# A change to a kernel

A Trainium2 kernel in Tile. Each change is traced through the code before it is run; then its result is given, and at the end why.

## The inputs

From the reference program:

~~~python
D_MODEL = 1024
BATCH = 1
SEQ = 512
DEPTH = 1
CHUNK = 64
EPS = 1e-6
D_A = D_MODEL
CONV_A = 3
D_B = D_MODEL
LRU_HEADS = 16
LRU_BW = D_B // LRU_HEADS
CONV_B = 4
LRU_C = 8.0
D_C = D_MODEL
RWKV_HEAD = 64
RWKV_HEADS = D_C // RWKV_HEAD
R_W = 64
R_A = 64
R_V = 32
R_G = 128
LNX_EPS = RWKV_HEAD * 1e-5
D_FF = 4 * D_MODEL
N_BRANCH = 3
COLS_A = 3 * D_A
COLS_B = 2 * D_B
COLS_GATE = N_BRANCH * D_MODEL
COLS_C = 3 * D_C + R_W + R_A + R_G
N_IN = COLS_A + COLS_B + COLS_GATE + COLS_C
DEPTH_2 = 2
GRID_W = 64
Q_BLOCK = 128
ROPE_THETA = 10000.0
MLA_HEADS = 8
MLA_Q_LORA = 512
MLA_KV_LORA = 256
MLA_NOPE = 64
MLA_ROPE = 32
MLA_V = 64
GQA_Q_HEADS = 8
GQA_KV_HEADS = 2
GQA_HEAD_DIM = 64
DIFF_HEADS = 8
DIFF_QK = 64
DIFF_V = 2 * DIFF_QK
REL_BUCKETS = 32
REL_MAX_DIST = 128
MOE_GROUPS = 4
MOE_EXPERTS_PER_GROUP = 8
MOE_EXPERTS = MOE_GROUPS * MOE_EXPERTS_PER_GROUP
MOE_TOP_K = 2
MOE_HIDDEN = 512
MOE_BLOCK = 128
AB_IN = sum(AB_SPLITS)
C_OUT = DIFF_HEADS * DIFF_V
def setup_inputs(seed=0):
    out = dict(first_inputs(seed))
    for name, value in second_inputs(seed + 1).items():
        if name != "x":
            out[name + "_2"] = value
    return out
def setup_inputs(seed=0):
    import zlib
    import numpy as np
    out = dict(_drawn_inputs(seed))
    spreads = {}
    factors = {'merge_b': 8.0,
     'lru_conv_b': 5.93,
     'lru_ba': 8.0,
     'lru_bi': 8.0,
     'rwkv_w2': 8.0,
     'rwkv_a0': 3.889,
     'rwkv_a2': 3.914,
     'rwkv_kk': 3.74,
     'rwkv_ka': 3.554,
     'rwkv_lnx_g': 3.142,
     'rwkv_lnx_b': 8.0,
     'norm_mix_2': 8.0,
     'norm_ffn_2': 4.076,
     'ab_q_a_norm_2': 8.0,
     'ab_w_qb_2': 3.135,
     'ab_kv_a_norm_2': 8.0,
     'ab_mla_qn_2': 8.0,
     'ab_mla_kn_2': 8.0,
     'ab_gqa_qn_2': 8.0,
     'ab_gqa_kn_2': 8.0,
     'c_qn_2': 8.0,
     'c_kn_2': 8.0,
     'c_lam_q1_2': 6.641,
     'c_lam_k1_2': 3.791,
     'c_lam_q2_2': 5.016,
     'c_lam_k2_2': 200.0,
     'c_subln_2': 8.0,
     'moe_b_group_2': 5.707,
     'moe_b_expert_2': 7.805}
    for name, (base, spread) in spreads.items():
        noise = np.random.default_rng([zlib.crc32(name.encode()), seed]).standard_normal(out[name].shape)
        drawn = base * np.exp(spread * noise) if base else spread * noise
        out[name] = __import__('jax').numpy.asarray(drawn.astype(out[name].dtype))
    for name, factor in factors.items():
        out[name] = (out[name] * factor).astype(out[name].dtype)
    return out
~~~

## The kernel

This version passes the check below. Parts that the changes do not touch are left out, as marked.

~~~python
import math
from contextlib import ExitStack
import numpy as np
import concourse.bass as bass
import concourse.tile as tile
from concourse import mybir
F32 = mybir.dt.float32
F32R = mybir.dt.float32r
I32 = mybir.dt.int32
AF = mybir.ActivationFunctionType
ALU = mybir.AluOpType
AX = mybir.AxisListType
PSUM = bass.MemoryType.PSUM
DRAM = bass.MemoryType.DRAM
P = 128
# ... lines 16 to 18 left out
L = 32
FIRST_ORDER = [(n[0], int(n[1])) for n in "a0 r0 r1 a1 r2 r3 a2 c0 c1 r4 r5 a3 a4 c2 c3 r6 r7 a5 c4 c5 a6 a7 c6 c7".split()]
NCH = T // L
# ... lines 22 to 35 left out
def lay_out_first(i):
# ... lines 37 to 52 left out
    for j in range(NJ):
        for o in (base, base + D, base + 2 * D, D, 2 * D, 0, 3 * D, 4 * D, 5 * D, 6 * D, 7 * D):
            order.append(np.arange(o + j * P, o + (j + 1) * P))
    win = np.stack([np.ascontiguousarray(w_in[:, o]).reshape(NJ, P, P).transpose(1, 0, 2).reshape(P, D) for o in order])
    bd = []
    for n in ("lru_wa", "lru_wi"):
# ... lines 59 to 63 left out
        bd.append(b)
# ... lines 65 to 74 left out
def shape_constants():
    ident = np.eye(P, dtype=np.float32)
# ... lines 77 to 79 left out
    s, t = np.meshgrid(np.arange(L), np.arange(L), indexing="ij")
    m = np.concatenate([(s < t), (s <= t)], axis=1).astype(np.float32)
    mask = np.tile(m, (4, 1))
    reset = np.zeros((P, NCH, L + 1), np.float32)
    reset[:, :, 0] = 1
    return dict(ident=ident, blk=blk, mask=mask, reset=reset.reshape(P, -1))
class Ctx:
    pass
def split3(nc, hi, lo, full, eng_lo=None):
    nc.scalar.activation(hi, full, AF.Copy)
# ... lines 90 to 111 left out
def weights(nc, K):
    while len(K.got) < 2 and K.plan:
# ... lines 114 to 124 left out
        K.got.append((wh, wl))
# ... lines 126 to 128 left out
def to_channels(nc, K, ps, xn, k):
    pt = ps.tile([P, T], F32, tag="mm", name="pt")
    for b in range(4):
        nc.tensor.transpose(pt[:, b * P:(b + 1) * P], xn[:, b, k * P:(k + 1) * P], K.ident)
    return pt
def channels(nc, K, ps, xn, gain, shift=None):
    for k in range(NJ):
        pt = to_channels(nc, K, ps, xn, k)
        if shift is None:
            nc.scalar.activation(K.hh[:, k], pt, AF.Copy, scale=gain(k))
# ... lines 139 to 144 left out
def first_block(tc, K, d, stage=9, dbg=None):
# ... lines 146 to 149 left out
    pool2 = lambda name, bufs=1, **k: es2.enter_context(tc.tile_pool(name=name, bufs=bufs, **k))
    cst = pool2("cst1")
    ps = pool2("ps1", 3, space=PSUM)
    psx = pool2("psx1", 2, space=PSUM)
# ... lines 154 to 165 left out
    mask = load([P, 2 * L], d["mask"], "mask", eng=nc.scalar)
    reset = load([P, NCH * (L + 1)], d["reset"], "reset", eng=nc.scalar)
    ident = K.ident
# ... lines 169 to 179 left out
    rk = pool2("rk", 4)
# ... lines 181 to 224 left out
    nc.vector.scalar_tensor_tensor(cen, blk, -1.0 / 64, ident, op0=ALU.mult, op1=ALU.add)
# ... lines 226 to 248 left out
    def side(g, wait=0):
        sides.append([g, wait])
    def shift(out, src, mu, om):
        nc.scalar.activation(out, src, AF.Copy, scale=om)
# ... lines 253 to 255 left out
    shift(xwa, o, mul[:, 0:1], oml[:, 0:1])
    nc.scalar.activation(xwa[:64], xwa[:64], AF.Tanh)
    xg = cst.tile([P, T], F32, name="xg")
    o = dense(1, "xg")
    shift(xg, o, mul[:, 1:2], oml[:, 1:2])
    nc.scalar.activation(xg, xg, AF.Tanh, scale=0.5)
    nc.vector.tensor_scalar(xg, xg, 0.5, 0.5, op0=ALU.mult, op1=ALU.add)
    NB = 2
    vz = [cst.tile([P, NCH, NB, 64], F32, name=f"vz{i}") for i in range(2)]
    psr = psc.tile([P, 2, NB, 64], F32, name="psr")
    nc.vector.memset(psr, 0.0)
    mt = {}
    m_t = {}
    def wtile(name, n=T):
        return tp.tile([P, n], F32, tag="t", name=name, bufs=K.nt)
    def wpart(src, name):
        t = tp.tile([P, src.shape[-1]], F32, tag="wj" + name, name=name)
        nc.scalar.dma_start(t, src)
        return t
    def head_sums(sq, w, c, op):
        a = psx.tile([P, 4, 2], F32, tag="x", name="hsum")
        for b in range(4):
            nc.tensor.matmul(a[:, b], sq[:, b * P:(b + 1) * P], w, start=True, stop=True)
        r = K.small.tile([P, 4, 2], F32, tag="hr", name="hr")
        nc.vector.tensor_scalar(r, a, c, None, op0=op)
        nc.gpsimd.tensor_tensor(r, r, K.mhalf.unsqueeze(1).to_broadcast([P, 4, 2]), op=ALU.pow)
        nc.vector.tensor_copy(sq.rearrange("p (c l) -> p c l", l=64),
                              r.rearrange("p b h -> p (b h)").unsqueeze(2).to_broadcast([P, 8, 64]))
        return sq
    def head_turn(rb):
        o = psx.tile([P, T], F32, tag="x", name="hrb")
        for b in range(4):
            nc.tensor.transpose(o[:, b * P:(b + 1) * P], rb[:, b * P:(b + 1) * P], ident)
        return o
    def rkv(j, st):
        jj = j % NB
        i0 = 2 + 11 * j
        t_ = {}
        def mixed(n, q):
            o = dense(i0 + q, n)
            t_[n] = wtile(n + "s")
            shift(t_[n], o, V("mu_" + n, j), DV("ommu_" + n, j))
        z = psx.tile([P, T], F32, tag="x", name="z")
        w2a2 = wpart(d["w2a2"][:, j * P:(j + 1) * P], "w2a2")
        nc.tensor.matmul(z, w2a2[:64], xwa[:64], start=True, stop=True)
        th = wtile("th")
        nc.scalar.activation(th, z, AF.Tanh, scale=0.5, bias=DV("hrwkv_w0", j))
        az = psx.tile([P, T], F32, tag="x", name="az")
        nc.tensor.matmul(az, w2a2[64:], xwa[64:], start=True, stop=True, tile_position=(64, 0))
        ta = wtile("ta")
        nc.scalar.activation(ta, az, AF.Tanh, scale=0.5, bias=DV("hrwkv_a0", j))
        mixed("k", 1)
        ks = t_["k"]
        sq = wtile("sq")
        nc.scalar.activation(sq, ks, AF.Square, scale=V("rwkv_kk", j))
        wc = rk.tile([P, NCH, L + 1], F32, tag="wc", name="wc", bufs=1)
        wi = rk.tile([P, NCH, L + 1], F32, tag="wi", name="wi", bufs=1)
        f2 = lambda t: t.rearrange("p c l -> p (c l)")
        y3 = th.rearrange("p (c l) -> p c l", l=L)
        q = wc[:, :, 1:]
        nc.gpsimd.memset(wc[:, :, 0:1], 0.0)
        nc.gpsimd.tensor_scalar(th, th, -0.5 * EC, -0.5 * EC, op0=ALU.mult, op1=ALU.add)
        nc.vector.scalar_tensor_tensor(q, y3, EXPC[4] / EXPC[5], y3, op0=ALU.add, op1=ALU.mult)
        for n in (3, 2, 1, 0):
            nc.vector.scalar_tensor_tensor(q, q, EXPC[n] / EXPC[5], y3, op0=ALU.add, op1=ALU.mult)
        nc.vector.tensor_scalar(q, q, EXPC[5], 1.0, op0=ALU.mult, op1=ALU.add)
        mixed("r", 0)
        rs = t_["r"]
        rb = head_sums(sq, blk2, 1e-24, ALU.max)
        nc.vector.tensor_tensor_scan(f2(wc), f2(wc), reset, 0.0, op0=ALU.mult, op1=ALU.add)
        nc.vector.reciprocal(wi, wc)
        nc.gpsimd.tensor_copy(st["wl"][:, jj], wc[:, :, L:L + 1].rearrange("p c l -> p (c l)"))
        kp = wtile("kp")
        nc.gpsimd.tensor_scalar(kp, ta, DV("hrwkv_ka", j), DV("1rwkv_ka", j), op0=ALU.mult, op1=ALU.add)
        nc.vector.tensor_tensor(kp, kp, ks, op=ALU.mult)
        nc.gpsimd.tensor_scalar(ta, ta, 0.5, 0.5, op0=ALU.mult, op1=ALU.add)
        mixed("v", 2)
        vs = t_["v"]
        def rest():
            rn = head_turn(rb)
# ... lines 336 to 345 stand in the diff
            nc.vector.scalar_tensor_tensor(kp, kp, V("rwkv_rk", j), rs, op0=ALU.mult, op1=ALU.mult)
            yield 4
            bo = psx.tile([P, T], F32, tag="x", name="bo")
            nc.tensor.matmul(bo, blk, kp, start=True, stop=True)
            bv = rk.tile([P, T], F32, tag="bv", name="bv")
            nc.vector.tensor_tensor(bv, bo, vs, op=ALU.mult)
            MT = rk.tile([P, NCH, 2 * L], F32, tag="MT", name="MT")
            BK = rk.tile([P, NCH, 64], F32, tag="BK", name="BK")
            for hb in range(2):
                if hb:
                    yield
                pm = psx.tile([P, 8, 2 * L], F32, tag="x", name="pm")
                for c8 in range(8):
                    if c8 == 4:
                        yield
                    c = hb * 8 + c8
# ... lines 362 to 368 stand in the diff
                q = slice(64 * h, 64 * h + L)
                nc.sync.dma_start(st["ad"][jj, h].rearrange("c s t -> s c t"), MT[q, :, 0:L])
            yield
            for hb in range(2):
                if hb:
                    yield
                pb = psx.tile([P, 8, 64], F32, tag="x", name="pb")
                for c8 in range(8):
                    if c8 == 4:
                        yield
                    c = hb * 8 + c8
                    for h in range(2):
                        q = slice(64 * h, 64 * h + 64)
                        nc.tensor.matmul(pb[q, c8], bk[q, c].rearrange("p a l -> p (a l)"), ident[q, q], start=True, stop=True,
                                         tile_position=(64 * h, 64 * h))
                nc.scalar.activation(BK[:, hb * 8:hb * 8 + 8], pb, AF.Copy)
            yield
            for hb in range(2):
                if hb:
                    yield
                pb = psx.tile([P, 8, 64], F32, tag="x", name="pvt")
                for c8 in range(8):
                    if c8 == 4:
                        yield
                    c = hb * 8 + c8
                    for h in range(2):
                        q = slice(64 * h, 64 * h + 64)
                        o = slice(64 * h + 32, 64 * h + 64)
                        nc.tensor.matmul(pb[o, c8], vs[q, c * L:(c + 1) * L], cen[q, q], start=True, stop=True,
                                         tile_position=(64 * h, 64 * h + 32))
                for h in range(2):
# ... lines 400 to 432 stand in the diff
            st["BK"].append(BK)
            st["bv"].append(bv)
        def then():
            yield from rest()
            if jj == NB - 1:
                side(batch(j // NB))
        side(then())
    def solve(st):
        n = NB * 2 * NCH
        at = tp.tile([n, L, L], F32, tag="at", name="at", bufs=1)
        xt = tp.tile([n, L, L], F32, tag="xt", name="xt", bufs=1)
        tm = tp.tile([n, L * L // 4 + 16], F32, tag="tm", name="tm", bufs=1)
        nc.sync.dma_start(at, st["ad"].rearrange("j h c s t -> (j h c) s t"))
        nc.gpsimd.memset(xt, 0.0)
        nc.gpsimd.memset(xt.rearrange("p s t -> p (s t)")[:, 0:L * L:L + 1], 1.0)
        for t in range(L - 1, 0, -1):
            w = L - t
            m = tm[:, :t * w].rearrange("p (s c) -> p s c", c=w)
            nc.vector.tensor_tensor(m, at[:, 0:t, t:t + 1].to_broadcast([n, t, w]),
                                    xt[:, t:t + 1, t:].to_broadcast([n, t, w]), op=ALU.mult)
# ... lines 453 to 494 stand in the diff
        ys = [psx.tile([P, T], F32, tag="y", name="y") for _ in range(NB)]
        heads = [(jj, h, slice(64 * h, 64 * h + 64)) for jj in range(NB) for h in range(2)]
        for c in range(NCH):
            uv = Vz[:, c]
            if c:
                for jj, h, q in heads:
                    nc.tensor.matmul(psr[64 * h:64 * h + 32, 0, jj], st["MT"][jj][q, c, 0:L], u0[q, jj], start=True, stop=True,
                                     tile_position=(64 * h, 64 * h))
                uv = tp.tile([P, NB, 64], F32, tag="uv", name="uv")
                nc.vector.tensor_tensor(uv, psr[:, 0], Vz[:, c], op=ALU.add)
            if c < NCH - 1:
                for jj, h, q in heads:
                    nc.tensor.matmul(psr[q, 1, jj], st["BK"][jj][q, c], uv[q, jj], start=True, stop=True,
                                     tile_position=(64 * h, 64 * h))
                un = tp.tile([P, NB, 64], F32, tag="un", name="un")
                wl = st["wl"][:, :, c:c + 1].to_broadcast([P, NB, 64])
                if c:
                    nc.vector.tensor_tensor(un, psr[:, 1], u0, op=ALU.add)
                    nc.vector.tensor_tensor(un, un, wl, op=ALU.mult)
                else:
                    nc.vector.tensor_tensor(un, psr[:, 1], wl, op=ALU.mult)
# ... lines 516 to 522 stand in the diff
    gc, m_d = {}, set()
    def rwkv_out(j, st, y):
        ysb = wtile("ysb")
        nc.scalar.activation(ysb, y, AF.Copy)
        sq = wtile("sq")
        nc.scalar.activation(sq, ysb, AF.Square)
        yield 2
        rb = head_sums(sq, blk2m, 64 * 1e-5, ALU.add)
        yield 4
        rn = head_turn(rb)
        nc.vector.tensor_tensor(ysb, ysb, rn, op=ALU.mult)
        nc.gpsimd.tensor_scalar(ysb, ysb, V("rwkv_lnx_g", j), V("rwkv_lnx_b", j), op0=ALU.mult, op1=ALU.add)
        nc.gpsimd.tensor_tensor(ysb, ysb, st["bv"][j % NB], op=ALU.add)
        gg = psx.tile([P, T], F32, tag="x", name="gg")
        nc.tensor.matmul(gg, wpart(d["g2"][:, j * P:(j + 1) * P], "g2"), xg, start=True, stop=True)
        nc.vector.tensor_tensor(ysb, ysb, gg, op=ALU.mult)
        yield
        while j not in m_d:
            yield
        m_ = reload_m(j)
        while j not in gc:
            yield
        nc.vector.scalar_tensor_tensor(ysb, gc.pop(j), 1.0, ysb, op0=ALU.add, op1=ALU.mult)
        nc.gpsimd.tensor_tensor(m_, m_, ysb, op=ALU.add)
        m_t[j] = m_
        if j < NJ - 2:
            nc.sync.dma_start(dm[j], m_)
    dm = K.dram.tile([NJ, P, T], F32, name="dm")
    def reload_m(j):
        m_ = wtile("m")
        nc.sync.dma_start(m_, dm[j])
        return m_
    def gate(o, j, n):
        t = wtile("gt" + n)
        nc.scalar.activation(t, o, AF.Tanh, scale=0.5, bias=DV("hmerge_b" + n, j))
        return t
    def lru(j, u, r_):
        lru_w = tp.tile([P, 2, P], F32, tag="lruw", name="lruw")
        nc.scalar.dma_start(lru_w, d["lru_w"][:, :, j])
        ga = psx.tile([P, T], F32, tag="x", name="ga")
        nc.tensor.matmul(ga, lru_w[:, 0], u, start=True, stop=True)
        tg = wtile("tg")
        nc.scalar.activation(tg, ga, AF.Tanh, scale=0.5, bias=DV("hlru_ba", j))
        gi = psx.tile([P, T], F32, tag="x", name="gi")
        nc.tensor.matmul(gi, lru_w[:, 1], u, start=True, stop=True)
        ti = wtile("ti")
        nc.scalar.activation(ti, gi, AF.Tanh, scale=0.5, bias=DV("hlru_bi", j))
        nc.vector.scalar_tensor_tensor(u, ti, 1.0, u, op0=ALU.add, op1=ALU.mult)
        aa = wtile("aa")
        nc.scalar.activation(aa, tg, AF.Exp, scale=sp4n[:, j:j + 1], bias=sp4n[:, j:j + 1])
        for _ in range(3):
            nc.scalar.activation(aa, aa, AF.Square)
        nc.scalar.activation(tg, tg, AF.Tanh, scale=sp4[:, j:j + 1], bias=sp4[:, j:j + 1])
        nc.scalar.activation(ti, aa, AF.Square)
        nc.vector.scalar_tensor_tensor(tg, ti, 1.0, tg, op0=ALU.add, op1=ALU.mult)
        nc.scalar.activation(tg, tg, AF.Sqrt, scale=0.0625)
        nc.vector.memset(tg[:, 0:1], 0.25)
        nc.gpsimd.tensor_tensor(u, u, tg, op=ALU.mult)
        hb = r_["hb"] = wtile("hb")
        nc.vector.tensor_tensor_scan(hb, aa, u, 0.0, op0=ALU.mult, op1=ALU.add)
        yield
    def abg(j):
        i0 = 2 + 11 * j + 3
        o = dense(i0, "c")
        cs = wtile("cs")
        nc.scalar.activation(cs, o, AF.Copy)
        o = dense(i0 + 1, "x")
        cx = wtile("cx", T + 2)
        nc.gpsimd.memset(cx[:, 0:2], 0.0)
        nc.vector.tensor_tensor(cx[:, 2:], cs, o, op=ALU.mult)
        ya = wtile("ya")
        nc.gpsimd.tensor_scalar(ya, cx[:, 2:], V("ca2", j), 0.0, op0=ALU.mult, op1=ALU.add)
        nc.vector.scalar_tensor_tensor(ya, cx[:, 0:T], V("ca0", j), ya, op0=ALU.mult, op1=ALU.add)
        nc.vector.scalar_tensor_tensor(ya, cx[:, 1:T + 1], V("ca1", j), ya, op0=ALU.mult, op1=ALU.add)
        o = dense(i0 + 2, "b")
        nc.vector.tensor_tensor(ya, ya, o, op=ALU.mult)
        o = dense(i0 + 3, "xb")
        xb = wtile("xb", T + 3)
        nc.gpsimd.memset(xb[:, 0:3], 0.0)
        nc.scalar.activation(xb[:, 3:], o, AF.Copy)
        u = wtile("u")
        nc.gpsimd.tensor_scalar(u, xb[:, 3:], V("cb3", j), V("lru_conv_b", j), op0=ALU.mult, op1=ALU.add)
        for t in range(3):
            nc.vector.scalar_tensor_tensor(u, xb[:, t:t + T], V(f"cb{t}", j), u, op0=ALU.mult, op1=ALU.add)
        r_ = {}
        side(lru(j, u, r_), 3)
        o = dense(i0 + 4, "gb")
        g2_ = wtile("gb2")
        nc.scalar.activation(g2_, o, AF.Square)
        nc.gpsimd.tensor_scalar(g2_, g2_, math.sqrt(2 / math.pi) * 0.044715, math.sqrt(2 / math.pi), op0=ALU.mult, op1=ALU.add)
        nc.vector.tensor_tensor(g2_, g2_, o, op=ALU.mult)
        nc.scalar.activation(g2_, g2_, AF.Tanh)
        nc.vector.scalar_tensor_tensor(g2_, g2_, 1.0, o, op0=ALU.add, op1=ALU.mult)
        hb = r_["hb"]
        nc.gpsimd.tensor_tensor(hb, hb, g2_, op=ALU.mult)
        t = gate(dense(i0 + 5, "ga"), j, "a")
        m_ = wtile("m")
        nc.vector.scalar_tensor_tensor(m_, t, 1.0, ya, op0=ALU.add, op1=ALU.mult)
        if dbg and "qa" in dbg:
            nc.sync.dma_start(dbg["qa"][j], m_)
        t = gate(dense(i0 + 6, "gb"), j, "b")
        nc.vector.scalar_tensor_tensor(hb, t, 1.0, hb, op0=ALU.add, op1=ALU.mult)
        if dbg and "qb" in dbg:
            nc.sync.dma_start(dbg["qb"][j], hb)
        nc.gpsimd.tensor_tensor(m_, m_, hb, op=ALU.add)
        nc.sync.dma_start(dm[j], m_)
        m_d.add(j)
    def new_state(b):
# ... lines 631 to 637 stand in the diff
        solve(st)
        yield 24
        yield from apply_solved(st)
        yield
        ys = chain(st)
        yield 28
        for j in range(NB):
            side(rwkv_out(NB * b + j, st, ys[j]))
            yield 4
    for kind, j in FIRST_ORDER:
        if kind == "r":
            if j % NB == 0:
                sts[j // NB] = new_state(j // NB)
            rkv(j, sts[j // NB])
        elif kind == "a":
            abg(j)
        else:
            gc[j] = gate(dense(2 + 11 * j + 10, "gc"), j, "c")
        if (kind, j) == ("a", 1) and "c_oh" in d:
            bias_rows(tc, K, d, wtile, psx)
    while sides:
        step()
    for j in range(NJ - 2):
        m_t[j] = reload_m(j)
    if stage == 1:
        for j in range(NJ):
            nc.sync.dma_start(dbg["m"][j], m_t[j])
    for j in range(NJ):
        nc.scalar.activation(hh[:, j], m_t[j], AF.Copy, scale=0.5)
        nc.vector.scalar_tensor_tensor(hl[:, j], m_t[j], 0.5, hh[:, j].bitcast(F32), op0=ALU.mult, op1=ALU.subtract)
    es2.close()
    x = K.x = K.es.enter_context(tc.tile_pool(name="xp", bufs=1, reuse_waits="tile")).tile([P, 4, D], F32, name="x")
    K.tmp = K.es.enter_context(tc.tile_pool(name="tmp", bufs=2, reuse_waits="tile"))
    K.es_gm = ExitStack()
    gm = K.es_gm.enter_context(tc.tile_pool(name="gm", bufs=1, reuse_waits="tile"))
    pool3 = lambda name, bufs=1, **k: es.enter_context(tc.tile_pool(name=name, bufs=bufs, reuse_waits="tile", **k))
    tp = pool3("tp2", 3)
    xnp = pool3("xnp2")
    gp = pool3("gp2", 2)
    ps = pool3("ps2", 4, space=PSUM)
    psa = pool3("psa2", 4, space=PSUM)
    for b in range(4):
        nc.sync.dma_start(x[:, b], xr[:, b])
    g2n = xnp.tile([P, NJ], F32, name="g2n")
    nc.scalar.dma_start(g2n, d["pv"][:, VI["norm2_g"] * NJ:(VI["norm2_g"] + 1) * NJ])
    fg = xnp.tile([P, D], F32, name="fg")
    nc.scalar.dma_start(fg, d["final_g"].unsqueeze(0).to_broadcast([P, D]))
    xn = xnp.tile([P, 4, D], F32, name="xn")
    side = ada(tc, K, d, tp, ps) if "ada_w" in d else iter(())
    n_tick = [0]
    def tick():
        n_tick[0] += 1
        for _ in range(1 + n_tick[0] % 2):
            next(side, None)
    def plan_rows(w, n, first_row=0):
        for half in range(2):
            plan(K, w[first_row:first_row + n // 2, half])
    def rows_product(w, n, lhs, first_row=0, accs=(psa, psa), done=None):
        for half in range(2):
            acc = [accs[half].tile([P, T], F32, tag="acc" if accs[half] is psa else "mm", name="acc") for _ in range(4)]
            for i in range(n // 2):
                wh, wl = weights(nc, K)
                tick()
                for b in range(4):
                    t = slice(b * P, (b + 1) * P)
                    for q in range(2):
                        ah, al = lhs(2 * i + q)
                        c = slice(q * T, (q + 1) * T)
                        s0, s1 = i == 0 and q == 0, i == n // 2 - 1 and q == 1
                        nc.tensor.matmul(acc[b], ah[:, t], wh[:, c], start=s0, stop=False)
                        nc.tensor.matmul(acc[b], ah[:, t], wl[:, c], start=False, stop=False)
                        nc.tensor.matmul(acc[b], al[:, t], wh[:, c], start=False, stop=s1)
            for b in range(4):
                xs = x[:, b, half * T:(half + 1) * T]
                nc.vector.tensor_tensor(xs, xs, acc[b], op=ALU.add)
                if done:
                    done(b, half)
    ss = sums(K, "x")
    def scaled(b, half):
        row_squares(nc, K, ss, x, b, half)
# ... lines 718 to 731 left out
    def up(g):
        gh = gp.tile([P, G, T], F32R, tag="gh", name="gh")
        gl = gp.tile([P, G, T], F32R, tag="gl", name="gl")
        for q in range(G):
# ... lines 736 to 738 left out
            for k in range(NJ):
                c = slice(k * P, (k + 1) * P)
# ... lines 741 to 747 left out
    def final(b, half):
        c = slice(half * T, (half + 1) * T)
# ... lines 750 to 752 left out
        if half:
# ... lines 754 to 756 left out
            K.r1.append(r1)
# ... lines 758 to 762 left out
    for g in range(4):
        nxt = up(g + 1) if g < 3 else None
        if g == 3:
            for _ in side:
# ... lines 767 to 784 left out
def second_constants():
    t = np.arange(T)
    mc, ms = _rope(t, 32)
    rc, rs = _rope(t // 64, 32)
    cc, cs = _rope(t % 64, 32)
    return dict(rope_m=np.ascontiguousarray(np.stack([_tok(mc), _tok(ms)], 1)),
                rope_g=np.ascontiguousarray(np.stack([_tok(np.stack([rc, cc], 1)), _tok(np.stack([rs, cs], 1))], 1)))
# ... lines 792 to 800 left out
    one = np.ones(32, np.float32)
# ... lines 802 to 819 left out
def ada(tc, K, d, tp, ps):
# ... lines 821 to 833 left out
    for l in range(2):
        mod = K.cg.tile([P, 6, NJ], F32, name=f"mod{l}")
        for q in range(6):
            acc = tp.tile([P, D], F32, tag="adac", name="adac", bufs=2)
            for k in range(NJ):
                yield
# ... lines 840 to 849 left out
        K.mod.append(mod)
# ... lines 851 to 855 left out
def row_half(nc, K, o, out, col, h):
    for k in range(4):
        nc.tensor.matmul(o[:, k * P:(k + 1) * P], col[:, 4 * h + k:4 * h + k + 1].to_broadcast([P, P]), K.ident, start=True, stop=True)
    nc.scalar.activation(out[:, h * T:(h + 1) * T], o, AF.Copy)
# ... lines 860 to 891 left out
def tok_product(nc, K, psa, n, kper, nk, lhs):
    acc = [psa.tile([P, T], F32, tag="acc", name="acc")[:, :n] for _ in range(4)]
    for i in range(nk // kper):
        wh, wl = weights(nc, K)
        for b in range(4):
            t = slice(b * P, (b + 1) * P)
            for q in range(kper):
                k = i * kper + q
                ah, al = lhs(k)
                c = slice(q * n, (q + 1) * n)
# ... lines 902 to 908 left out
def residual(nc, K, psa, x, lhs, ss, between):
    for half in range(2):
        c = slice(half * T, (half + 1) * T)
# ... lines 912 to 917 left out
def scores(nc, S, qT, kT, rows, t):
    kw = dict(tile_position=(rows.start, 0)) if rows.stop - rows.start <= 64 else {}
# ... lines 920 to 922 left out
def pipeline(n, stages):
    last = max(lag for lag, _ in stages)
# ... lines 925 to 928 left out
def attention_ab(tc, K, d, dbg=None):
# ... lines 930 to 949 left out
    for b, a in enumerate(tok_product(nc, K, psa, 512, 2, NJ, hlhs)):
        nc.scalar.activation(gq[:, b, 0:8].rearrange("p h e -> p (h e)"), a, AF.Copy)
    for b, a in enumerate(tok_product(nc, K, psa, 256, 4, NJ, hlhs)):
        nc.scalar.activation(gq[:, b, 8:12].rearrange("p (h q) e -> p h q e", q=2),
                             a[:, :128].rearrange("p (h e) -> p h e", e=64).unsqueeze(2).to_broadcast([P, 2, 2, 64]), AF.Copy)
        nc.scalar.activation(vg[:, b].rearrange("p h e -> p (h e)"), a[:, 128:], AF.Copy)
# ... lines 956 to 984 left out
    st = qk.tile([P, 2, 4], F32, name="st")
    sr = qk.tile([P, 2, 4], F32, name="sr")
    for b, a in enumerate(tok_product(nc, K, psa, 512, 2, NJ, hlhs)):
        nc.scalar.activation(cq[:, b], a, AF.Copy)
        nc.scalar.activation(K.junk, cq[:, b], AF.Square, accum_out=st[:, 0, b:b + 1])
    for b, a in enumerate(tok_product(nc, K, psa, 288, 2, NJ, hlhs)):
        nc.scalar.activation(ckv[:, b], a, AF.Copy)
# ... lines 992 to 997 left out
    for k in range(6):
        src = cq[:, :, k * P:(k + 1) * P] if k < 4 else ckv[:, :, (k - 4) * P:(k - 3) * P]
        pt = ps.tile([P, T], F32, tag="mm", name="pt")
        for b in range(4):
            nc.tensor.transpose(pt[:, b * P:(b + 1) * P], src[:, b], K.ident)
        nc.scalar.activation(cth[:, k], pt, AF.Copy, scale=lng[:, k:k + 1])
# ... lines 1004 to 1011 left out
    for i in range(2):
        for b, a in enumerate(tok_product(nc, K, psa, 384, 2, 4, clhs)):
            nc.scalar.activation(mq[:, b, 4 * i:4 * i + 4].rearrange("p h e -> p (h e)"), a, AF.Copy, scale=sr[:, 0, b:b + 1])
    for i in range(2):
        for b, a in enumerate(tok_product(nc, K, psa, 512, 2, 2, vlhs)):
            a4 = a.rearrange("p (h e) -> p h e", e=128)
            nc.scalar.activation(mq[:, b, 8 + 4 * i:12 + 4 * i, 0:64], a4[:, :, :64], AF.Copy, scale=sr[:, 1, b:b + 1])
            nc.scalar.activation(va[:, b, 4 * i:4 * i + 4], a4[:, :, 64:], AF.Copy, scale=sr[:, 1, b:b + 1])
# ... lines 1020 to 1029 left out
    def heads_T(src, n, tag, scale):
        pt = pst.tile([P, T], F32, tag="t", name="ht")
        for b in range(4):
            nc.tensor.transpose(pt[:n, b * P:(b + 1) * P], src[:, b], K.ident)
        h = qt.tile([P, T], F32R, tag=tag + "h", name=tag + "h")
        lo = qt.tile([P, T], F32R, tag=tag + "l", name=tag + "l")
        nc.scalar.activation(h[:n], pt[:n], AF.Copy, scale=scale)
# ... lines 1037 to 1064 left out
    def soft(n):
        u, b = n // 4, n % 4
        S = pss.tile([P, T], F32, tag="S", name="S")
        scores(nc, S, qTs[u], kTs[u], slice(64 * (u % 2), 64 * (u % 2) + 64) if u < 8 else slice(0, 96), slice(b * P, (b + 1) * P))
# ... lines 1069 to 1075 left out
    def turn(n):
# ... lines 1077 to 1079 left out
        pt = pst.tile([P, 4, P], F32, tag="t", name="prT")
        for k in range(4):
            nc.tensor.transpose(pt[:, k], prs[n][:, k * P:(k + 1) * P], K.ident)
        if b % 2:
            nc.scalar.activation(PTs[u][:, :, b * P:(b + 1) * P], pt, AF.Copy)
        else:
            nc.vector.tensor_copy(PTs[u][:, :, b * P:(b + 1) * P], pt)
    def values(n):
# ... lines 1088 to 1091 left out
        for k in range(4):
            for i in range(2):
                v = vg[:, k, j // 2] if j < 4 else va[:, k, 2 * (j - 4) + i]
                nc.tensor.matmul(o[64 * i:64 * i + 64], v, PTs[2 * j + i][:, k], start=k == 0, stop=k == 3, tile_position=(0, 64 * i))
        j = (j + 4) % 8
        nc.scalar.activation(K.hh[:, j], o, AF.Copy)
# ... lines 1098 to 1127 left out
def lay_out_moe(i):
# ... lines 1129 to 1131 left out
    for l in range(2):
        w = np.concatenate([g("moe_w_group")[l], g("moe_w_expert")[l].transpose(1, 0, 2).reshape(D, NE)], 1)
        w = np.concatenate([w, np.zeros((D, 28), w.dtype)], 1)
        wr.append(w.reshape(NJ, P, 64).transpose(1, 0, 2))
        br.append(np.concatenate([g("moe_b_group")[l], g("moe_b_expert")[l].reshape(NE)]))
# ... lines 1137 to 1149 left out
def router_weights(nc, K, l, psa):
# ... lines 1151 to 1161 left out
    V.tensor_tensor(sel, K.ident[:, 0:36], K.ident[:, 64:100], op=ALU.add)
    K.router = gain, shift, wr, sel
def moe(tc, K, d, l, dbg=None):
# ... lines 1165 to 1187 left out
    pl = pu.tile([P, T], F32, tag="u0", name="pl")
    for k in range(NJ):
        pt = px.tile([P, T], F32, tag="x", name="pt")
        for b in range(4):
            nc.tensor.transpose(pt[:, b * P:(b + 1) * P], x[:, b, k * P:(k + 1) * P], K.ident)
        hT = t1.tile([P, T], F32, tag="hT", name="hT", bufs=3)
        if k % 2:
            S_.activation(hT, pt, AF.Copy)
        else:
            V.tensor_copy(hT, pt)
        z = slice(64 * (k % 2), 64 * (k % 2) + 64)
        nc.tensor.matmul(pl[z], wg[:, k], hT, start=k < 2, stop=k >= NJ - 2, tile_position=(0, z.start))
    lt = t1.tile([P, T], F32, name="lt")
    S_.activation(lt, pl, AF.Copy)
# ... lines 1202 to 1205 left out
    for b in range(4):
        for h in range(2):
            c = slice(h * T, (h + 1) * T)
# ... lines 1209 to 1260 left out
    def gather(g):
# ... lines 1262 to 1271 left out
        for k2 in range(4):
            o = px.tile([P, 2, 256], F32, tag="x", name="xg")
            for i in range(2):
                c = slice((2 * k2 + i) * P, (2 * k2 + i + 1) * P)
# ... lines 1276 to 1299 left out
    def turn(n, src, q, dst):
        o = px.tile([P, T], F32, tag="c", name="rowt")
        for b in range(4):
            nc.tensor.matmul(o[:, b * P:(b + 1) * P], src[:, q, b:b + 1].to_broadcast([P, P]), K.ident, start=True, stop=True)
        if n % 2:
            S_.activation(dst, o, AF.Copy)
# ... lines 1306 to 1350 left out
    def pair(q, xe):
# ... lines 1352 to 1357 left out
        ys = [wk.tile([P, T], F32, tag="y", name="y") for _ in range(2)]
# ... lines 1359 to 1368 left out
        for i in range(4):
            ws = [load_e(d["moe_w_up"][l, e], i) for e in es2]
            for kk in range(2):
                k = 2 * i + kk
                for h in range(2):
                    for z in range(2):
                        s = slice(64 * z, 64 * z + 64)
                        nc.tensor.matmul(o[h][s], xe[:, k, c0 + 64 * z:c0 + 64 * z + 64], ws[z][:, kk, h * T:(h + 1) * T],
                                         start=k == 0, stop=k == NJ - 1, tile_position=(0, 64 * z))
        S_.activation(sl, o[0], AF.Silu)
        V.scalar_tensor_tensor(sl, o[1], gs1[:, 0:1], sl, op0=ALU.mult, op1=ALU.mult)
        pt = px.tile([P, 4, P], F32, tag="x", name="aT")
        for k in range(4):
            nc.tensor.transpose(pt[:, k], sl[:, k * P:(k + 1) * P], K.ident)
        S_.activation(aT, pt, AF.Copy)
        o = [pd.tile([P, T], F32, tag=f"d{h}", name=f"d{h}") for h in range(2)]
        for i in range(2):
            ws = [load_e(d["moe_w_down"][l, e], i) for e in es2]
            for kk in range(2):
                k = 2 * i + kk
                for h in range(2):
                    for z in range(2):
                        s = slice(64 * z, 64 * z + 64)
                        nc.tensor.matmul(o[h][s], aT[:, k, s], ws[z][:, kk, h * T:(h + 1) * T],
                                         start=k == 0, stop=k == 3, tile_position=(0, 64 * z))
# ... lines 1394 to 1398 left out
    def combine(GT, yh, yl):
        for h in range(2):
            for b in range(4):
# ... lines 1402 to 1405 left out
                c = slice(h * T, (h + 1) * T)
# ... lines 1407 to 1422 left out
def gather_more(nc, K, og, iota, hhv, hlv, modulate, xo, new_gm, new_tmp, new_xr, new_ps):
# ... lines 1424 to 1429 left out
    for h in range(2):
# ... lines 1431 to 1435 left out
        S_.activation(xr, o[:64], AF.Copy)
        o = new_ps().rearrange("p (c e) -> p c e", e=P)[:, :, :64]
        for c in range(4):
            nc.tensor.transpose(o[:, c], xr[:, c * P:(c + 1) * P], K.ident[:64, :64])
        for c in range(4):
            modulate(V if h else S_, xo[:, 4 * h + c], o[:, c], 4 * h + c)
def overflow(tc, K, d, l, k_):
# ... lines 1443 to 1459 left out
    with tc.For_i(0, nb, 1) as it:
        with tc.tile_pool(name=f"ow{l}", bufs=6, reuse_waits="tile") as ow, \
# ... lines 1462 to 1480 left out
            for i in range(4):
                w = load_e(d["moe_w_up"], i)
                for kk in range(2):
                    k = 2 * i + kk
                    for a in range(2):
                        for z in range(2):
                            nc.tensor.matmul(u[a][64 * z:64 * z + 64], xe[:, k], w[:, kk, a * T + z * 256:a * T + z * 256 + 256],
                                             start=k == 0, stop=k == NJ - 1, tile_position=(0, 64 * z))
# ... lines 1489 to 1492 left out
            for c in range(2):
                nc.tensor.transpose(pt[:, c], sl[:, c * P:(c + 1) * P], K.ident)
            aT = wk.tile([P, 2, P], F32, name="aT")
            S_.activation(aT, pt, AF.Copy)
            y = pq.tile([P, T], F32, tag="y", name="y")
            for i in range(2):
                w = load_e(d["moe_w_down"], i)
                for kk in range(2):
                    for z in range(2):
                        nc.tensor.matmul(y[64 * z:64 * z + 64], aT[:, kk, 64 * i:64 * i + 64], w[:, kk, z * T:(z + 1) * T],
                                         start=i == 0 and kk == 0, stop=i == 1 and kk == 1, tile_position=(0, 64 * z))
# ... lines 1504 to 1506 left out
            for h in range(2):
                q = slice(64 * h, 64 * h + 64)
                V.tensor_tensor(ys[q], y[q], g2b[q, h * T:(h + 1) * T], op=ALU.mult)
            split3(nc, yh, yl, ys)
            for b in range(4):
                for h in range(2):
                    q = slice(64 * h, 64 * h + 64)
                    o = ps.tile([P, T], F32, tag="c", name="cb", bufs=3)
                    t = GT[q, b * P:(b + 1) * P]
                    nc.tensor.matmul(o, t, yh[q], start=True, stop=False, tile_position=(64 * h, 0))
                    nc.tensor.matmul(o, t, yl[q], start=False, stop=True, tile_position=(64 * h, 0))
                    c = slice(h * T, (h + 1) * T)
# ... lines 1519 to 1548 left out
def bias_rows(tc, K, d, wtile, ps):
# ... lines 1550 to 1554 left out
    for h in range(2):
        c = slice(h * T, (h + 1) * T)
# ... lines 1557 to 1559 left out
        nc.tensor.matmul(o[:8], rb[:32, :8], oh[:32], start=True, stop=True, tile_position=(0, 0))
# ... lines 1561 to 1580 left out
def mixer_c(tc, K, d, dbg=None):
# ... lines 1582 to 1611 left out
    for gi in range(2):
        for wi, nm in ((0 + gi, "q"), (2 + gi, "k"), (4 + gi, "v")):
            t = qk.tile([P, 4, 512], F32, name=f"c{nm}{gi}")
            for b, a in enumerate(tok_product(nc, K, psa, T, 2, NJ, hlhs)):
                if b % 2 or nm != "v":
                    S_.activation(t[:, b], a, AF.Copy)
# ... lines 1618 to 1627 left out
                later.append((t[:, b].rearrange("p (h e) -> p h e", e=64), rr))
# ... lines 1629 to 1640 left out
    def heads_T(src, tag, g):
        pt = pst.tile([P, T], F32, tag="t", name="ht")
        for b in range(4):
            nc.tensor.transpose(pt[:, b * P:(b + 1) * P], src[:, b], K.ident)
        h = qt.tile([P, T], F32R, tag=tag + "h", name=tag + "h")
        lo = qt.tile([P, T], F32R, tag=tag + "l", name=tag + "l")
        S_.activation(h, pt, AF.Copy, scale=g)
        V.scalar_tensor_tensor(lo, pt, g, h.bitcast(F32), op0=ALU.mult, op1=ALU.subtract)
        return h, lo
    st = {}
    def prepare(h):
        gi = h // 4
        e = slice(h % 4 * 128, h % 4 * 128 + 128)
# ... lines 1654 to 1661 left out
        c.rs = K.small.tile([P, 4, 2], F32, tag="rs", name="rs", bufs=3)
# ... lines 1663 to 1668 left out
    def soft(n):
        c, b = st[n // 4], n % 4
        t = slice(b * P, (b + 1) * P)
        pr = []
        sm = K.small.tile([P, 2], F32, tag="sm", name="sm", bufs=4)
        for s in range(2):
            S = pss.tile([P, T], F32, tag="S", name="S")
            scores(nc, S, c.qT, c.kT, slice(64 * s, 64 * s + 64), t)
# ... lines 1677 to 1681 left out
            pr.append(p)
        V.reciprocal(c.rs[:, b], sm)
        rho = K.small.tile([P, 1], F32, tag="rho", name="rho", bufs=4)
        V.scalar_tensor_tensor(rho, c.rs[:, b, 1:2], sm[:, 0:1], nlam, op0=ALU.mult, op1=ALU.mult)
        c.A[b] = pp.tile([P, T], F32, tag="A", name="A", bufs=3)
        V.scalar_tensor_tensor(c.A[b], pr[1], rho, pr[0], op0=ALU.mult, op1=ALU.add)
    def turn(n):
# ... lines 1689 to 1691 left out
        pt = pst.tile([P, 4, P], F32, tag="t", name="prT")
        for k in range(4):
            nc.tensor.transpose(pt[:, k], c.A[b][:, k * P:(k + 1) * P], K.ident)
        S_.activation(c.PT[:, :, b * P:(b + 1) * P], pt, AF.Copy)
    def values(n):
# ... lines 1697 to 1705 left out
        c.on = tp.tile([P, 4, P], F32, tag="on", name="on")
        S_.activation(c.on, o, AF.Copy)
        for b in range(4):
            S_.activation(sq[:, b * P:(b + 1) * P], c.on[:, b], AF.Square, scale=c.rs[:, b, 0:1], accum_out=ss[:, b:b + 1])
        rr = K.small.tile([P, 4], F32, tag="orr", name="orr")
        pow_rows(nc, K, ss, 128, 1e-6, rr)
        V.tensor_tensor(rr, rr, c.rs[:, :, 0], op=ALU.mult)
        G_.tensor_tensor(c.on, c.on, rr.unsqueeze(2).to_broadcast([P, 4, P]), op=ALU.mult)
    def finish(n):
# ... lines 1715 to 1717 left out
        pt = pst.tile([P, T], F32, tag="t", name="oT")
        for b in range(4):
            nc.tensor.transpose(pt[:, b * P:(b + 1) * P], st[h].on[:, b], K.ident)
        S_.activation(K.hh[:, h], pt, AF.Copy, scale=sub)
# ... lines 1722 to 1733 left out
def program(tc, d, out):
    nc = tc.nc
    with ExitStack() as es:
# ... lines 1737 to 1743 left out
        K.ident = cg.tile([P, P], F32, name="ident")
        nc.scalar.dma_start(K.ident, d["ident"])
# ... lines 1746 to 1773 left out
~~~

## The check

Each version is built for the chip and then run in the instruction-level simulator with its race detector on. The run must end, and the outputs must be finite and agree with the reference within bounds. A version can fail by a data race, a semaphore race, a deadlock, NaN or inf, wrong values, a read of memory that it has not written, or a refusal by the build. The simulator fills memory that was never written with NaN and refuses most reads of bytes that still belong to an earlier tile. Tile gives a tile its slot at its first write; tiles of one tag take their slots in the order in which the code first writes them, while other ready work may be reordered; a deadlock over slots is found when the kernel is built.

## Change 1, to the kernel above

~~~diff
--- before.py
+++ after.py
@@ -336,10 +336,10 @@
             kk = ks
             nc.vector.scalar_tensor_tensor(kk, ks, V("rwkv_kk", j), rn, op0=ALU.mult, op1=ALU.mult)
             c3 = lambda t: t.rearrange("p (c l) -> p c l", l=L)
-            ar = rk.tile([P, NCH, 2, L], F32, tag="ar", name="ar")
+            ar = rk.tile([P, 2, NCH, L], F32, tag="ar", name="ar")
             bk = rk.tile([P, NCH, 2, L], F32, tag="bk", name="bk", bufs=1)
-            nc.vector.scalar_tensor_tensor(ar[:, :, 0], c3(kk), -1.0, wc[:, :, 0:L], op0=ALU.mult, op1=ALU.mult)
-            nc.gpsimd.tensor_tensor(ar[:, :, 1], c3(rs), wc[:, :, 1:], op=ALU.mult)
+            nc.vector.scalar_tensor_tensor(ar[:, 0], c3(kk), -1.0, wc[:, :, 0:L], op0=ALU.mult, op1=ALU.mult)
+            nc.gpsimd.tensor_tensor(ar[:, 1], c3(rs), wc[:, :, 1:], op=ALU.mult)
             nc.vector.tensor_tensor(kk, kk, ta, op=ALU.mult)
             nc.vector.tensor_tensor(bk[:, :, 0], c3(kk), wi[:, :, 1:], op=ALU.mult)
             nc.gpsimd.tensor_tensor(bk[:, :, 1], c3(kp), wi[:, :, 1:], op=ALU.mult)
@@ -362,7 +362,7 @@
                     for h in range(2):
                         q = slice(64 * h, 64 * h + 64)
                         nc.tensor.matmul(pm[q, c8], bk[q, c].rearrange("p a l -> p (a l)"),
-                                         ar[q, c].rearrange("p a l -> p (a l)"), start=True, stop=True,
+                                         ar[q, :, c], start=True, stop=True,
                                          tile_position=(64 * h, 64 * h))
                 nc.vector.tensor_tensor(MT[:, hb * 8:hb * 8 + 8], pm, mask.unsqueeze(1).to_broadcast([P, 8, 2 * L]), op=ALU.mult)
             for h in range(2):
@@ -400,33 +400,26 @@
                     o = slice(64 * h + 32, 64 * h + 64)
                     nc.scalar.activation(st["vz"][o, hb * 8:hb * 8 + 8, jj], pb[o], AF.Copy)
             yield
-            AM = rk.tile([P, NCH // 2, 64], F32, tag="AM", name="AM", bufs=2)
-            pb = psx.tile([P, 8, 64], F32, tag="x", name="pam")
-            for c in range(NCH):
-                if c and c % 4 == 0:
-                    yield
-                for h in range(2):
-                    q = slice(64 * h, 64 * h + 64)
-                    o = slice(64 * h + 32 * (c % 2), 64 * h + 32 * (c % 2) + 32)
-                    nc.tensor.matmul(pb[o, c // 2], ar[q, c, 0], ident[q, q], start=True, stop=True, tile_position=(64 * h, o.start))
+            AM = rk.tile([P, 4, P], F32, tag="AM", name="AM", bufs=2)
+            pb = psx.tile([P, 4, P], F32, tag="x", name="pam")
+            for g in range(4):
+                nc.tensor.transpose(pb[:, g], ar[:, 0, 4 * g:4 * g + 4].rearrange("p c l -> p (c l)"), ident)
             nc.scalar.activation(AM, pb, AF.Copy)
             yield
-            for hb in range(2):
-                if hb:
+            MV = rk.tile([P, 2, 4, 64], F32, tag="MV", name="MV", bufs=2)
+            pb = [psx.tile([P, 4, 64], F32, tag="x", name="pmv") for _ in range(2)]
+            for g in range(4):
+                if g == 2:
                     yield
-                pb = psx.tile([P, 8, 64], F32, tag="x", name="pmv")
-                for c8 in range(8):
-                    if c8 == 4:
-                        yield
-                    c = hb * 8 + c8
+                for c4 in range(4):
+                    c = 4 * g + c4
                     for h in range(2):
-                        o = slice(64 * h, 64 * h + 32)
                         o2 = slice(64 * h + 32, 64 * h + 64)
-                        nc.tensor.matmul(pb[o, c8], MT[o2, c, 0:L], st["vz"][o2, c, jj], start=True, stop=True,
-                                         tile_position=(64 * h + 32, 64 * h))
-                for h in range(2):
-                    o = slice(64 * h, 64 * h + 32)
-                    nc.scalar.activation(st["vz"][o, hb * 8:hb * 8 + 8, jj], pb[o], AF.Copy)
+                        nc.tensor.matmul(pb[h][32 * c4:32 * c4 + 32, g], MT[o2, c, 0:L], st["vz"][o2, c, jj], start=True, stop=True,
+                                         tile_position=(64 * h + 32, 32 * c4))
+            nc.scalar.activation(MV[:, 0], pb[0], AF.Copy)
+            nc.vector.tensor_copy(MV[:, 1], pb[1])
+            st["MV"].append(MV)
             st["AM"].append(AM)
             st["ar"].append(ar)
             st["MT"].append(MT)
@@ -453,42 +446,29 @@
             nc.vector.tensor_tensor(xt[:, 0:t, t:], xt[:, 0:t, t:], m, op=ALU.add)
         nc.sync.dma_start(st["td"].rearrange("j h c s t -> (j h c) s t"), xt)
         for jj in range(NB):
-            TT = rk.tile([P, NCH, L], F32, tag="TT", name="TT", bufs=2)
+            TT = rk.tile([P, 2, 4, L], F32, tag="TT", name="TT", bufs=2)
             for h in range(2):
-                for i in range(2):
-                    nc.sync.dma_start(TT[64 * h + L * i:64 * h + L * i + L], st["td"][jj, h].rearrange("c s t -> s c t"))
+                nc.sync.dma_start(TT[:, h], st["td"][jj, h].rearrange("(g c) s t -> (c s) g t", c=4))
             st["TT"].append(TT)
     def apply_solved(st):
         for jj in range(NB):
             if jj:
                 yield
-            TT = st["TT"][jj]
-            AM, MT = st["AM"][jj], st["MT"][jj]
-            pt = [psx.tile([P, NCH // 2, L], F32, tag="x", name="pta") for _ in range(2)]
-            for c in range(NCH):
-                if c and c % 4 == 0:
+            TT, AM, MV, MT = (st[n][jj] for n in ("TT", "AM", "MV", "MT"))
+            for c4 in range(4):
+                if c4:
                     yield
-                for h in range(2):
-                    q = slice(64 * h, 64 * h + 64)
-                    o = slice(64 * h + 32 * (c % 2), 64 * h + 32 * (c % 2) + 32)
-                    nc.tensor.matmul(pt[c % 2][q, c // 2], AM[o, c // 2], TT[o, c], start=True, stop=True, tile_position=(o.start, 64 * h))
-            for i in range(2):
-                nc.vector.tensor_copy(MT[:, i:NCH:2, 0:L], pt[i])
-            yield
-            for hb in range(2):
-                if hb:
-                    yield
-                pt = psx.tile([P, 8, 64], F32, tag="x", name="ptm")
-                for c8 in range(8):
-                    if c8 == 4:
-                        yield
-                    c = hb * 8 + c8
+                r = slice(32 * c4, 32 * c4 + 32)
+                pt = psx.tile([P, 4, 96], F32, tag="x", name="pta")
+                for g in range(4):
                     for h in range(2):
-                        o = slice(64 * h, 64 * h + 32)
-                        nc.tensor.matmul(pt[o, c8], TT[o, c], st["vz"][o, c, jj], start=True, stop=True, tile_position=(64 * h, 64 * h))
+                        q, o = slice(64 * h, 64 * h + 64), slice(64 * h, 64 * h + 32)
+                        nc.tensor.matmul(pt[q, g, 0:L], AM[r, g, q], TT[r, h, g], start=True, stop=True, tile_position=(32 * c4, 64 * h))
+                        nc.tensor.matmul(pt[o, g, L:], TT[r, h, g], MV[r, h, g], start=True, stop=True, tile_position=(32 * c4, 64 * h))
+                nc.vector.tensor_copy(MT[:, c4:NCH:4, 0:L], pt[:, :, 0:L])
                 for h in range(2):
                     o = slice(64 * h, 64 * h + 32)
-                    nc.scalar.activation(st["vz"][o, hb * 8:hb * 8 + 8, jj], pt[o], AF.Copy)
+                    nc.scalar.activation(st["vz"][o, c4:NCH:4, jj], pt[o, :, L:], AF.Copy)
     def chain(st):
         Vz = st["vz"]
         u0 = None
@@ -516,7 +496,7 @@
             for jj, h, q in heads:
                 oo = ys[jj][q, c * L:(c + 1) * L]
                 if c:
-                    nc.tensor.matmul(oo, u0[q, jj], st["ar"][jj][q, c, 1], start=True, stop=False, tile_position=(64 * h, 64 * h))
+                    nc.tensor.matmul(oo, u0[q, jj], st["ar"][jj][q, 1, c], start=True, stop=False, tile_position=(64 * h, 64 * h))
                 nc.tensor.matmul(oo, uv[q, jj], st["MT"][jj][q, c, L:], start=c == 0, stop=True, tile_position=(64 * h, 64 * h))
             u0 = un
         return ys
@@ -631,7 +611,7 @@
         return dict(wl=rk.tile([P, NB, NCH], F32, tag="wl", name="wl", bufs=2), vz=vz[b % 2],
                     ad=drp.tile([NB, 2, NCH, L, L], F32, tag="ad", name="ad"),
                     td=drp.tile([NB, 2, NCH, L, L], F32, tag="td", name="td"),
-                    ar=[], MT=[], BK=[], bv=[], AM=[], TT=[])
+                    ar=[], MT=[], BK=[], bv=[], AM=[], TT=[], MV=[])
     sts = {}
     def batch(b):
         st = sts[b]
~~~

### Trace

**Step 1. The hunks.** T = 512, L = 32, NCH = 16, NB = 2.
- H1: `ar` (pool rk) goes from [P,16,2,32] to [P,2,16,32]; its two writers follow.
- H2: the moving operand of the `pm` matmul becomes `ar[q, :, c]`.
- H3a: `AM` becomes [P,4,128], built by four PE transposes into PSUM `pam` (psx, tag "x").
- H3b: new SBUF tile `MV` [P,2,4,64], tag "MV", bufs 2; two live `pmv` tiles of tag "x"; the copy into `vz[o]` is removed.
- H4a: `TT` becomes [P,2,4,32], two DMAs from `td` instead of four.
- H4b: `apply_solved` loops over c4; one PSUM tile `pta` [P,4,96]; strided copies to `MT` and `vz`.
- H5: `chain` reads `ar[q, 1, c]`.
- H6: `MV=[]` in the state.

**Step 2. H1, H2, H5.** `ar[:, 0]` is [P,16,32], matching `c3(kk)` and `wc[:, :, 0:L]`. Both halves are written, 4096 B per partition as before. `ar[q, :, c]` is [64,2,32] with steps 512 and 1 elements. For c = 15 it reads 480..511 and 992..1023, inside the 1024-element row, so no later dim leaves the partition's row. The stream order (a, then l) equals the old `(a l)`, 64 columns into `pm[q, c8]`. The Trainium skill does not say whether a two-dim free pattern needs a matching output shape; the element counts agree. `ar[q, 1, c]` is the same [64,32] r block as before.

**Step 3. H3a.** `ar[:, 0, 4g:4g+4]` is elements 128g..128g+127, contiguous, so `(c l)` merges. The transpose gives `pb[32*c4+l, g, ch] = ar[ch, 0, 4g+c4, l]`. `pb` is 4×128×4 = 2048 B, one bank, fp32 in and out. All four use the full array, and nothing accumulates. The ScalarE copy reads 128 partitions × 512 columns, all written. Columns 0..63 of `AM[r, g]` are head 0 and 64..127 head 1.

**Step 4. H3b, values and coverage.** Chunk c = 4g+c4 goes to `pb[h][32c4:32c4+32, g]`, shape [32,64]: lhsT `MT[o2, c, 0:L]` is [32,32], rhs `vz[o2, c, jj]` is [32,64].
- g=0, c4=0: tiles (32,0) into pb[0], (96,0) into pb[1].
- g=2, c4=1, c=9: (32,32), (96,32).
- g=3, c4=3, c=15: (32,96), (96,96).

Row position equals the operands' start partition, column position the output's. Each `pb[h]` sees one row tile only, and two live tiles have separate banks, so no two row tiles share a bank. All 128×4×64 elements of each are written before the copies. ScalarE reads pb[0] and VectorE pb[1], different banks. `vz[o2]` is written by the `pvt` copy earlier in `rest`.

**Step 5. H3b, slots of tag "x".** `psx = pool2("psx1", 2, space=PSUM)` gives two slots. Both `pmv` tiles are first written at g=0 and read only after g=3, with `if g == 2: yield` between. Question: can a third "x" tile be first written in that gap? Then its matmul needs a slot, and both are held until copies that depend on the g=2,3 matmuls.

Candidates to run in the gap, among others (`step` and `dense` are left out): other sides (`lru`: `ga`, `gi`; `rwkv_out`; `apply_solved`; `rest` of another j) and main code (`z`, `az`, `hsum` in `rkv`). The removed `apply_solved` held the same pattern: `pt = [psx.tile(...) for _ in range(2)]`, both written from c=0,1 and copied after c=15, with yields at c=4, 8, 12. Foreign "x" tiles were as likely there.

The mechanism decides. The first-write order among the tag is pmv0, pmv1, then the foreign tile. The g=2,3 matmuls are not first writes; their inputs `MT` and `vz` are written before g=0 and do not depend on the foreign tile. They are ready work that can be placed ahead of the waiting write. The copies follow, needing `MV` slots only, and free both banks. No cycle forms through "x" alone.

**Step 6. Slots of "MV".** Bufs 2, one tile per j, read last in `apply_solved` of batch j//2. MV of j=2 needs MV of j=0 released. In FIRST_ORDER, r2 and r3 come just after `r1 a1`, and `batch(0)` has `yield 24` after `solve`. Question: can `rest(2)` reach `pmv` before `apply_solved(0)` is traced? Then pmv0 and pmv1 of j=2 hold both "x" slots, their copies wait for an MV slot, and `pta`, later in tag order, waits for an "x" slot: a cycle.

Test against `AM`: `bufs=2` before and after, also released only by `apply_solved`, and written one yield before `pmv`. Had `rest(2)` written `pam` and `rest(3)` followed ahead of `pta`, the old pair of `pta` tiles, both live, would have had one slot only once `pam` of j=2 was stuck on AM. In the passing order `pam`(2) is likely traced after the first two `pta` tiles of batch 0. The change shortens things: `rest` loses yields only from `pam` onward (3 in AM, 1 in pmv), so `pam`(2) is reached as before, while `batch(0)` starts about four steps earlier, and `apply_solved` drops from 15 yields to 7. The margin grows. `step` and `dense` are left out, so the exact interleave cannot be counted.

The residual case: `pmv`(2) is two yields behind that point and needs four `pta` tiles of jj=0 traced first; the four-step gain covers the three yields between them.

**Step 7. H4a.** `td[jj, h]` is [16,32,32]; c and s are adjacent with strides 1024 and 32, so `(c s)` merges to 128 partitions of stride 32, g has stride 4096. `TT[32c4+s, h, g, t] = td[4g+c4, s, t]`, the layout of AM and MV. The read follows the tracked write of `td`; both h halves are filled.

**Step 8. H4b.** `pt` is 4×96×4 = 1536 B, one bank. Every matmul into one `pt` uses row 32·c4, so a single row tile per bank; each c4 takes a new tile.
- First matmul: `AM[r,g,q]` [32,64], `TT[r,h,g]` [32,32], output [64,32] at partition 64h, columns 96g..96g+31.
- Second: `TT` [32,32], `MV[r,h,g]` [32,64], output [32,64], columns 96g+32..96g+95.

Offsets are multiples of 128 B. Each has start and stop; the Trainium skill, "PSUM — Partial Sum Buffer", states that a starting matmul clears bits, not data, so earlier blocks survive. `pt[:, :, 0:L]` is written on all 128 partitions. `pt[o, :, L:]` is read only on 0..31 and 64..95, the written ones. `c4:NCH:4` gives 0,4,8,12 for c4=0 and 3,7,11,15 for c4=3, equal to 4g+c4. The VectorE and ScalarE reads share a tile, which Tile serializes by bank. The overwrite of `MT[..., 0:L]` follows the `ad` DMA and `pmv` reads as tracked dependencies.

**Step 9. `vz[o]` after the removed copy.** The only reader in between was the old `ptm` matmul, now on MV. `chain` reads `Vz[:, c]` after `apply_solved` wrote `o` for all 16 chunks and both jj.

**Step 10. Space.** MV adds 2×2048 B; TT falls from 2×2048 to 2×1024 B; AM is unchanged. Net +2 KiB; the total cannot be formed. PSUM tag "x" stays one bank per slot.

**Step 11. Weighing.** Values, coverage and banks close. The open risks, in order: a slot cycle on "x" with MV (steps 5, 6), then a build refusal for `ar[q, :, c]` or 2 KiB. The riskiest new access is the pair of `pmv` banks; `pb[h][32 * c4:32 * c4 + 32, g]` keeps one row tile per bank, and the shortened `apply_solved` frees MV in time. The forecast is a pass.

Verdict before the run: it passes the check (chance of passing: 66 in 100).

### Result

The version passed the check.

## Why change 1 passed

A near version failed with a data race:

~~~text
PsumBankConflict: PSUM bank conflict (core 0): PE WRITE(pta_1832) and the earlier PE WRITE(pta_1832) both use PSUM bank 4, partitions 0-31, and nothing orders them: the earlier instruction is PE instruction #991 and engine PE is only synchronized with PE instructions through #980. PSUM collision: two Tensor Engine matmuls from different row tiles (stationary operands at SBUF partitions 0 and 64, tiling mode 32x64) write the same PSUM bank quadrant (partitions 0-63 and 0-63) without ordering. The PE array runs different row tiles of one tiling mode concurrently; on trn2 this is NRT error 1004 (PSUM_COLLISION) at 4 or more fp32 columns per matmul and silently wrong sums at 1-2 columns.
[cut]
~~~

From that version to this one:

~~~diff
--- before.py
+++ after.py
@@ -456,31 +456,18 @@
                 yield
             TT, AM, MV, MT = (st[n][jj] for n in ("TT", "AM", "MV", "MT"))
-            pt = [psx.tile([P, NCH // 2, L], F32, tag="x", name="pta") for _ in range(2)]
             for c4 in range(4):
-                if c4 == 2:
+                if c4:
                     yield
                 r = slice(32 * c4, 32 * c4 + 32)
+                pt = psx.tile([P, 4, 96], F32, tag="x", name="pta")
                 for g in range(4):
                     for h in range(2):
-                        q = slice(64 * h, 64 * h + 64)
-                        nc.tensor.matmul(pt[c4 % 2][q, 2 * g + c4 // 2], AM[r, g, q], TT[r, h, g], start=True, stop=True,
-                                         tile_position=(32 * c4, 64 * h))
-            for i in range(2):
-                nc.vector.tensor_copy(MT[:, i:NCH:2, 0:L], pt[i])
-            yield
-            pt = [psx.tile([P, NCH // 2, 64], F32, tag="x", name="ptm") for _ in range(2)]
-            for c4 in range(4):
-                if c4 == 2:
-                    yield
-                r = slice(32 * c4, 32 * c4 + 32)
-                for g in range(4):
-                    for h in range(2):
-                        o = slice(64 * h, 64 * h + 32)
-                        nc.tensor.matmul(pt[c4 % 2][o, 2 * g + c4 // 2], TT[r, h, g], MV[r, h, g], start=True, stop=True,
-                                         tile_position=(32 * c4, 64 * h))
-            for i in range(2):
+                        q, o = slice(64 * h, 64 * h + 64), slice(64 * h, 64 * h + 32)
+                        nc.tensor.matmul(pt[q, g, 0:L], AM[r, g, q], TT[r, h, g], start=True, stop=True, tile_position=(32 * c4, 64 * h))
+                        nc.tensor.matmul(pt[o, g, L:], TT[r, h, g], MV[r, h, g], start=True, stop=True, tile_position=(32 * c4, 64 * h))
+                nc.vector.tensor_copy(MT[:, c4:NCH:4, 0:L], pt[:, :, 0:L])
                 for h in range(2):
                     o = slice(64 * h, 64 * h + 32)
-                    nc.scalar.activation(st["vz"][o, i:NCH:2, jj], pt[i][o], AF.Copy)
+                    nc.scalar.activation(st["vz"][o, c4:NCH:4, jj], pt[o, :, L:], AF.Copy)
     def chain(st):
         Vz = st["vz"]
~~~

The riskiest place was the PSUM output of `apply_solved`. The new layout puts chunk 4g+c4 on partitions 32·c4, so its matmuls use four row tiles. The deciding rule is in the message and in the Trainium skill, "PSUM — Partial Sum Buffer": matmuls from different row tiles of one tiling mode must not write one bank quadrant unordered.

The near version wrote `pt[c4 % 2][q, 2 * g + c4 // 2]`, so `pt[0]` took c4=0 and c4=2. Their stationary operands `AM[r, g, q]` start at partitions 0 and 64 and are 32x64. With h=0 both write partitions 0-63. That matches the pair in the message. `pt[1]` and the `ptm` tiles mix row tiles the same way; no run shows them.

The line that keeps the passing version right is `pt = psx.tile([P, 4, 96], F32, tag="x", name="pta")` inside the c4 loop. All 16 matmuls into one tile use row `32 * c4`. Where a later c4 reuses a bank, it waits for the copies out of the earlier tile. `pb[h]` does the same for `pmv`, with rows 32 and 96 in separate banks.

The kernel before the change also had `pt[c % 2]`, with two row tiles per bank. There `o.start` moved with h, so the two row tiles wrote disjoint partitions, 0-63 and 64-127.

On a chip. No chip run of this version is shown, and a pass in the simulator leaves that open.

The trace in hindsight. Step 8 decided it: one row tile per `pt`, a new tile per c4. Step 11 named `pmv` as riskiest, while the near version broke at `pta`.

Step 6 miscounts. "1 in pmv" is false: that block drops from 3 yields to 1, a loss of 2, so "about four steps earlier" is five by yield count. "`pmv`(2) is two yields behind" is false for its first write, which comes one yield after `pam`.

Steps 5 and 6 rested on the left-out `step` and `dense`; step 10 had no total. The result settles the slot cycle, the 2 KiB, and the build's acceptance of `ar[q, :, c]`.

To carry over. When a change moves matmul operands to other start partitions, list for each PSUM tile the row position and output partitions of every matmul into it. Two row tiles of one tiling mode that write the same bank quadrant need separate tiles, or a wait or an explicit drain that orders them.
